# A change to a kernel

A Trainium2 kernel in Tile. Each change is traced through the code before it is run; then its result is given, and at the end why.

## The inputs

From the reference program:

~~~python
D_MODEL = 1024
BATCH = 1
SEQ = 1024
DEPTH = 1
MEM_LEN = 256
EPS = 1e-6
GM_WIDTH = D_MODEL
GM_CHUNK = 128
GM_GROUP_CH = 128
GM_GROUPS = GM_WIDTH // GM_GROUP_CH
S5_WIDTH = D_MODEL // 2
S5_GROUP_CH = 16
S5_GROUPS = S5_WIDTH // S5_GROUP_CH
S5_STATE = 64
CA_HEADS = 4
CA_HEAD_DIM = D_MODEL // CA_HEADS
FFN_HIDDEN = ((8 * D_MODEL + 3 * 256 - 1) // (3 * 256)) * 256
IN_COLS = 2 * GM_WIDTH + S5_WIDTH + 2 * D_MODEL
SPLIT_POINTS = (2 * GM_WIDTH, 2 * GM_WIDTH + S5_WIDTH, 2 * GM_WIDTH + S5_WIDTH + D_MODEL)
kernel_name = 'hybrid_gmlp_s5_memxattn_block'
~~~

The reference program's inputs, by name, type and shape:

~~~text
x: float32 [1, 1024, 1024]
mem: float32 [1, 256, 1024]
g_mix_pre: float32 [1, 1024]
w_in: float32 [1, 1024, 4608]
gm_ln_g: float32 [1, 1024]
gm_ln_b: float32 [1, 1024]
gm_w_s: float32 [1, 8, 128, 128]
gm_b_s: float32 [1, 8, 128]
s5_lam_re: float32 [1, 32, 64]
s5_lam_im: float32 [1, 32, 64]
s5_log_step: float32 [1, 32]
s5_b_re: float32 [1, 32, 64, 16]
s5_b_im: float32 [1, 32, 64, 16]
s5_c_re: float32 [1, 32, 16, 64]
s5_c_im: float32 [1, 32, 16, 64]
s5_d: float32 [1, 32, 16]
s5_w_glu: float32 [1, 512, 512]
w_br_gm: float32 [1, 1024, 1024]
w_br_s5: float32 [1, 512, 1024]
w_mix_out: float32 [1, 1024, 1024]
g_mix_post: float32 [1, 1024]
g_ca_pre: float32 [1, 1024]
g_mem: float32 [1, 1024]
ca_w_q: float32 [1, 1024, 1024]
ca_w_kv: float32 [1, 1024, 2048]
ca_w_o: float32 [1, 1024, 1024]
g_ca_post: float32 [1, 1024]
g_ffn_pre: float32 [1, 1024]
ffn_w_gu: float32 [1, 1024, 5632]
ffn_w_down: float32 [1, 2816, 1024]
g_ffn_post: float32 [1, 1024]
~~~

## The kernel

This version passes the check below. Parts that the changes do not touch are left out, as marked.

~~~python
import math
from contextlib import ExitStack
import concourse.bass as bass
import concourse.tile as tile
from concourse import mybir
from concourse._compat import with_exitstack
from concourse.masks import make_identity
F = mybir.dt.float32
R = mybir.dt.float32r
BF = mybir.dt.bfloat16
I32 = mybir.dt.int32
AF = mybir.ActivationFunctionType
ALU = mybir.AluOpType
AX = mybir.AxisListType
P = 128
D = 1024
SEQ = 1024
MEM = 256
EPS = 1e-6
NG = 32
NST = 64
CH = 16
HID = 2816
NACT = 38
NWS = 8
NRAW = 3
LOOK = 3
NCL = 4
NTAIL = 6
SIDES = ("A11", "S1", "S2", "S4", "A12", "S3", "A22")
MAGIC = 12582912.0
class Builder:
    def __init__(self, ctx, tc, ins):
        self.tc, self.nc, self.ins = tc, tc.nc, ins
        self.cp = ctx.enter_context(tc.tile_pool(name="cp", bufs=1))
        self.act = ctx.enter_context(tc.tile_pool(name="act", bufs=NACT))
        self.wr = ctx.enter_context(tc.tile_pool(name="wr", bufs=NRAW))
        self.ws = ctx.enter_context(tc.tile_pool(name="ws", bufs=NWS))
        self.pp = ctx.enter_context(tc.tile_pool(name="pp", bufs=8, space=bass.MemoryType.PSUM))
        self.dr = ctx.enter_context(tc.tile_pool(name="dr", bufs=1, space=bass.MemoryType.DRAM))
        self.jk = ctx.enter_context(tc.tile_pool(name="jk", bufs=2))
        self.stp = ctx.enter_context(tc.tile_pool(name="stp", bufs=8))
        self.now = 0
        self.queue = []
        self.plan = []
        self.nd = self.nsp = self.cur = 0
        self.live = 0
        self.raws, self.pairs = {}, {}
    def slot(self, dt=F):
        return self.act.tile([P, 1024], dt, name="act", tag="act")
    def bank(self):
        return self.pp.tile([P, 512], F, name="ps", tag="ps")
    def bg(self, gen, delay=1):
        self.queue.append([self.now + delay, gen])
    def sub(self):
        self.now += 1
        for q in list(self.queue):
            if q[0] <= self.now:
                n = next(q[1], None)
                if n is None:
                    self.queue.remove(q)
                else:
                    q[0] = self.now + n
        self.pump()
    def drain(self):
        while self.queue:
            self.sub()
    def pump(self, n=1):
        while n and self.nsp < len(self.plan) and self.live < NWS - 1 and self.nsp < self.cur + LOOK:
            self.split()
            n -= 1
    def load(self):
        while self.nd < len(self.plan) and self.nd < self.nsp + NRAW:
            src, shape = self.plan[self.nd][1:]
            t = self.wr.tile([P, 1024], F, name="wr", tag="wr")
            v = t if len(shape) == 1 else t.rearrange("p (k c) -> p k c", k=shape[0])
            self.nc.sync.dma_start(v, src)
            self.raws[self.nd] = t
            self.nd += 1
    def split(self):
        self.load()
        t = self.raws.pop(self.nsp)
        hi = self.ws.tile([P, 1024], R, name="ws", tag="ws")
        lo = self.ws.tile([P, 1024], R, name="ws", tag="ws")
        self.nc.scalar.copy(hi, t)
        self.nc.vector.tensor_tensor(out=lo, in0=t, in1=hi.bitcast(F), op=ALU.subtract)
        shape = self.plan[self.nsp][2]
# ... lines 88 to 92 left out
        self.load()
    def get(self, key):
        assert self.plan[self.cur][0] == key, (self.plan[self.cur][0], key)
        while self.nsp <= self.cur:
            assert self.live < NWS - 1
            self.split()
        self.cur += 1
        return self.pairs.pop(self.cur - 1)
    def rel(self):
        self.live -= 2
    def rsqrt_ops(self, y, v, t):
        yield lambda: self.ts(y.bitcast(I32), v.bitcast(I32), -0.5, ALU.mult, 1597463007.0, ALU.add)
        for _ in range(3):
            yield lambda: self.stt(t, y, -0.5, y, ALU.mult, ALU.mult)
            yield lambda: self.tt(t, t, v, ALU.mult)
            yield lambda: self.stt(y, t, 1.5, y, ALU.add, ALU.mult)
    def tt(self, out, a, b, op):
        self.nc.vector.tensor_tensor(out=out, in0=a, in1=b, op=op)
    def stt(self, out, a, s, b, op0, op1):
        self.nc.vector.scalar_tensor_tensor(out=out, in0=a, scalar=s, in1=b, op0=op0, op1=op1)
    def ts(self, out, a, s1, op0, s2=None, op1=None):
        if s2 is None:
            self.nc.vector.tensor_scalar(out=out, in0=a, scalar1=s1, scalar2=None, op0=op0)
        else:
            self.nc.vector.tensor_scalar(out=out, in0=a, scalar1=s1, scalar2=s2, op0=op0, op1=op1)
    def round(self, out, x, f):
        self.ts(out, x, f, ALU.mult, MAGIC, ALU.add)
        self.ts(out, out, -MAGIC, ALU.add)
# ... lines 121 to 175 left out
    def s5_params_a(self):
# ... lines 177 to 187 left out
        self.dT = self.cp.tile([CH, NG], F, name="dT", tag="dT")
# ... lines 189 to 208 left out
        tmp = self.pq[:, 576:704].rearrange("p (d g) -> p d g", d=4)
# ... lines 210 to 235 left out
        self.al, self.be = c(17), c(18)
# ... lines 237 to 245 left out
    def norm1(self, cs, sn, a, b):
        self.tt(a, cs, cs, ALU.mult)
        self.tt(b, sn, sn, ALU.mult)
        self.tt(a, a, b, ALU.add)
        self.ts(a, a, -0.5, ALU.mult, 1.5, ALU.add)
        self.tt(cs, cs, a, ALU.mult)
        self.tt(sn, sn, a, ALU.mult)
# ... lines 253 to 264 left out
        tmp = self.pq[:, 576:832].rearrange("p (i g) -> p i g", i=8)
# ... lines 266 to 330 left out
        al, be = (e.unsqueeze(2).to_broadcast([P, NG, CH]) for e in (self.al, self.be))
# ... lines 332 to 344 left out
    def s5_a(self, b):
        g = slice(4 * b, 4 * b + 4)
        S = self.s5s[b] = {}
# ... lines 348 to 377 left out
        uu = S["u"] = self.slot()
# ... lines 379 to 409 left out
        uu, bs = S["u"], S["bs"]
# ... lines 411 to 424 left out
        p1, p2 = self.bank(), self.bank()
# ... lines 426 to 444 left out
    def s5_d(self, b):
        nc, S = self.nc, self.s5s.pop(b)
        uu, cc = S["u"], S["cc"]
        py = self.bank()
# ... lines 449 to 460 left out
        yield 1
    def mm(self, ps, a, b, start, stop, more=False):
        self.nc.tensor.matmul(ps, a, b, start=start, stop=stop, skip_group_check=more)
    def mm3(self, ps, a, b, first, last, more=False):
        self.mm(ps, a[0], b[0], first, False, more)
        self.mm(ps, a[0], b[1], False, False, more)
        self.mm(ps, a[1], b[0], False, last, more)
    def put(self, dst, src):
        self.nc.scalar.copy(dst[0], src)
        self.nc.vector.tensor_tensor(out=dst[1], in0=src, in1=dst[0].bitcast(F), op=ALU.subtract)
    def put_scaled(self, dst, src, col):
        self.nc.scalar.mul(dst[0], src, col)
        self.stt(dst[1], src, col, dst[0].bitcast(F), ALU.mult, ALU.subtract)
    def pair(self):
        return self.slot(R), self.slot(R)
    def tblock(self, ps, w, c, xs, n=8, every=2):
        for k in range(n):
            self.mm3(ps, (w[0][:, k, c:c + 128], w[1][:, k, c:c + 128]), xs(k), k == 0, k == n - 1)
            if k % every == every - 1:
                self.sub()
    def nblock(self, pss, w, k0, xs, last):
        for t, ps in enumerate(pss):
            for kk in range(2):
                self.mm3(ps, xs(k0 + kk, t), (w[0][:, kk], w[1][:, kk]), k0 + kk == 0, last and kk == 1)
            self.sub()
    def rms_ops(self, st, n):
        v, y, t = st[:, 8:8 + n], st[:, 16:16 + n], st[:, 24:24 + n]
        yield lambda: self.ts(v, st[:, 0:n], 1.0 / D, ALU.mult, EPS, ALU.add)
        yield from self.rsqrt_ops(y, v, t)
    def rms(self, st, n):
        for f in self.rms_ops(st, n):
            f()
        return st[:, 16:16 + n]
    def rms_slow(self, st, n, k=4):
        for j, f in enumerate(self.rms_ops(st, n)):
            f()
            if j % k == k - 1:
                yield 1
    def newst(self):
        return self.stp.tile([P, 64], F, name="st", tag="st")
    def square(self, src, col, n=1024):
        j = self.jk.tile([P, 1024], BF, name="jk", tag="jk", bufs=1)
        self.nc.scalar.activation(out=j[:, 0:n], in_=src, func=AF.Square, accum_out=col)
    def bcast(self, src):
        t = self.slot()
        self.nc.sync.dma_start(t, src.partition_broadcast(P))
        return t
    def turn(self, xs, gi, dst, ks=range(8)):
        for k in ks:
            ps = self.bank()
            for t, x in enumerate(xs):
                self.nc.tensor.transpose(ps[:, t * 128:t * 128 + 128], x[:, k * 128:k * 128 + 128], self.ident)
            self.put_scaled(dst(k), ps[:, 0:128 * len(xs)], self.gc[:, gi * 8 + k:gi * 8 + k + 1])
            yield 1
    def halves(self):
        return [[None] * 4, [None] * 4]
    def hv(self, tt, half, k, new=False):
        if tt[half][k // 2] is None:
            assert new
            tt[half][k // 2] = self.pair()
        o = (k % 2) * 512
        return tuple(x[:, o:o + 512] for x in tt[half][k // 2])
    def consts(self):
        nc, i = self.nc, self.ins
        self.ident = self.cp.tile([P, P], F, name="ident", tag="ident")
        make_identity(nc, self.ident)
        g = self.cp.tile([32, P], F, name="grow", tag="grow")
        for j, n in enumerate(("g_mix_pre", "g_ca_pre", "g_ffn_pre", "g_mem")):
            nc.sync.dma_start(g[8 * j:8 * j + 8], i[n][0].rearrange("(k p) -> k p", p=P))
        self.gc = self.cp.tile([P, 32], F, name="gc", tag="gc")
        ps = self.bank()
        nc.tensor.transpose(ps[:, 0:32], g, self.ident[0:32, 0:32])
        nc.vector.tensor_copy(self.gc, ps[:, 0:32])
    def make_plan(self):
        i, pl = self.ins, self.plan
        T = lambda key, w, c, n=128: pl.append((key, w[:, c:c + n].rearrange("(k p) c -> p k c", p=P), (w.shape[0] // P, n)))
        N = lambda key, w, c, kp: pl.append((key, w[256 * kp:256 * kp + 256, c:c + 512].rearrange("(k p) c -> p k c", p=P), (2, 512)))
        kv, wi = i["ca_w_kv"][0], i["w_in"][0]
        for m in range(8):
            T(("k", m), kv, m * 128)
        for cb in range(2):
            for kp in range(4):
                N(("kv", cb, kp), kv, 1024 + cb * 512, kp)
        for kp in range(4):
            N(("s5", kp), wi, 2048, kp)
# ... lines 546 to 552 left out
        for m in range(4):
            T(("bs", m), i["w_br_s5"][0], m * 256, 256)
        for cb in range(2):
            for kp in range(4):
                N(("v", cb, kp), wi, 1024 + cb * 512, kp)
        for m in range(2, 8):
            T(("u", m), wi, m * 128)
        for m in range(8):
            T(("a", m), i["w_br_gm"][0], m * 128)
        for n in ("w_mix_out", "q", "ca_w_o"):
            for half in range(2):
                if n == "q":
                    for m in range(8):
                        T((n, half, m), i["ca_w_q"][0], m * 128)
                    continue
                for cb in range(2):
                    for kp in range(4):
                        N((n, half, cb, kp), i[n][0], cb * 512, kp)
        gu = i["ffn_w_gu"][0]
        for m in tuple(range(NCL)) * 2:
            T(("g", m), gu, m * 128)
            T(("uu", m), gu, HID + m * 128)
    def start(self):
        nc, i = self.nc, self.ins
        mem, x = i["mem"][0], i["x"][0]
        self.kvd = self.dr.tile([4, P, 1024], F, name="kvd", tag="kvd")
        ms = [self.slot() for _ in range(2)]
        for t, m in enumerate(ms):
            nc.sync.dma_start(m, mem[t * 128:t * 128 + 128])
        self.consts()
        self.load()
        xs = [self.slot() for _ in range(8)]
        lx = lambda half: [nc.sync.dma_start(xs[t], x[t * 128:t * 128 + 128]) for t in range(4 * half, 4 * half + 4)]
        lx(0)
        st = self.newst()
        for t, m in enumerate(ms):
            self.square(m, st[:, t:t + 1])
        self.pump()
        r = self.rms(st, 2)
        nc.scalar.mul(ms[0], ms[0], r[:, 0:1])
        self.ts(ms[1], ms[1], r[:, 1:2], ALU.mult)
        self.pump()
        mt = [self.pair(), self.pair()]
        mv = lambda k: tuple(s[:, (k % 4) * 256:(k % 4) * 256 + 256] for s in mt[k // 4])
        for _ in self.turn(ms, 3, mv):
            pass
        ms = None
        self.hT = [self.pair() for _ in range(8)]
        hs = self.hs = lambda half: lambda k: tuple(s[:, half * 512:half * 512 + 512] for s in self.hT[k])
        def xgen():
            for half in range(2):
                st = self.newst()
                for t in range(4):
                    self.square(xs[4 * half + t], st[:, t:t + 1])
                    yield 1
                if not half:
                    lx(1)
                r = self.rms(st, 4)
                for t in range(4):
                    self.ts(xs[4 * half + t], xs[4 * half + t], r[:, t:t + 1], ALU.mult)
                yield 4
                yield from self.turn(xs[4 * half:4 * half + 4], 0, hs(half))
                for t in range(4):
                    xs[4 * half + t] = None
            self.xok = True
            self.s5_load()
            self.bg(self.s5_gen(), 5)
        self.bg(xgen())
        for c in range(2):
            ks = self.slot()
            for m in range(4 * c, 4 * c + 4):
                if m % 2 == 0:
                    ps = self.bank()
                w = self.get(("k", m))
                self.tblock(ps[:, (m % 2) * 256:(m % 2) * 256 + 256], w, 0, mv, every=4)
                self.rel()
                if m % 2:
                    nc.scalar.copy(ks[:, (m % 4 - 1) * 256:(m % 4 + 1) * 256], ps)
            nc.scalar.dma_start(self.kvd[c], ks)
        vs = [self.slot(), self.slot()]
        for cb in range(2):
# ... lines 634 to 685 left out
        for half in range(2):
# ... lines 687 to 699 left out
    def gates(self):
        nc = self.nc
        self.gd = {n: self.dr.tile([8, P, 1024], F, name=n + "d", tag=n + "d") for n in ("ga", "gb", "mb")}
# ... lines 703 to 714 left out
    def u_block(self, m):
        w = self.get(("u", m))
        u = self.us[m] = self.slot()
        for half in range(2):
            ps = self.bank()
            self.tblock(ps, w, 0, self.hs(half))
            self.nc.scalar.activation(out=u[:, half * 512:half * 512 + 512], in_=ps, func=AF.Gelu_apprx_tanh)
            if half:
                self.rel()
# ... lines 724 to 750 left out
        def lg(m):
            gb[m] = self.slot()
            nc.sync.dma_start(gb[m], self.gd["gb"][m])
# ... lines 754 to 772 left out
    def tmp(self):
        return self.jk.tile([P, 512], F, name="tm", tag="tm")
    def v_phase(self):
# ... lines 776 to 780 left out
        def ln(half):
# ... lines 782 to 785 left out
            for t in range(4):
                j = self.jk.tile([P, 1024], BF, name="jk", tag="jk", bufs=1)
# ... lines 788 to 801 left out
        for cb in range(2):
# ... lines 803 to 822 left out
        def wturn():
            for h in range(2):
                ps = self.bank()
                for g in range(4):
                    o = (4 * h + g) * 128
                    nc.tensor.transpose(ps[:, g * 128:g * 128 + 128], w[:, o:o + 128], self.ident)
                nc.scalar.copy(self.wt[:, h * 512:h * 512 + 512], ps)
                yield 1
# ... lines 831 to 835 left out
        def gates(gs):
            for g in gs:
                yield from gate(g)
# ... lines 839 to 862 left out
        for _ in gate(7):
            pass
    def merge(self):
        nc = self.nc
        ld = {}
        def lg(m):
            ld[m] = (self.slot(), self.slot())
            nc.sync.dma_start(ld[m][0], self.gd["ga"][m])
            nc.sync.dma_start(ld[m][1], self.gd["mb"][m])
        lg(0)
        self.mg = self.halves()
        for m in range(8):
            if m < 7:
                lg(m + 1)
            w = self.get(("a", m))
            g, b = ld.pop(m)
            for half in range(2):
                o = slice(half * 512, half * 512 + 512)
                ps = self.bank()
                self.tblock(ps, w, 0, lambda k: tuple(s[:, o] for s in self.ygm[k]))
                self.tt(g[:, o], ps, g[:, o], ALU.mult)
                self.tt(g[:, o], g[:, o], b[:, o], ALU.add)
                self.put(self.hv(self.mg, half, m, True), g[:, o])
                if half:
                    self.rel()
        self.ygm = self.wt = self.vg = None
    def proj(self, key, src, resid, gpost, spill, gi, sink=None):
        nc = self.nc
        gB = self.bcast(gpost)
        dst = self.halves()
        def chain(half, st, os_, xr):
            self.tt(st[:, 0:4], st[:, 40:44], st[:, 44:48], ALU.add)
            yield from self.rms_slow(st, 4)
            nst = self.newst()
            for t in range(5):
                if t < 4:
                    self.stt(os_[t], os_[t], st[:, 16 + t:17 + t], gB, ALU.mult, ALU.mult)
                    self.tt(xr[t], xr[t], os_[t], ALU.add)
                if t:
                    self.square(xr[t - 1], nst[:, t - 1:t])
                    nc.scalar.dma_start(spill[4 * half + t - 1], xr[t - 1])
                yield 2
            yield from self.rms_slow(nst, 4)
            yield 1
            r = nst[:, 16:20]
            for t in range(4):
                if t % 2:
                    self.ts(os_[t], xr[t], r[:, t:t + 1], ALU.mult)
                else:
                    nc.scalar.mul(os_[t], xr[t], r[:, t:t + 1])
                yield 1
            yield 1
            if sink:
                yield from sink(half, os_)
            else:
                yield from self.turn(os_, gi, lambda k: self.hv(dst, half, k, True))
        for half in range(2):
            st = self.newst()
            if None in src[half]:
                self.drain()
            os_ = [self.slot() for _ in range(4)]
            xr = [self.slot() for _ in range(4)]
            for t in range(4):
                nc.sync.dma_start(xr[t], resid[4 * half + t])
            for cb in range(2):
                pss = [self.bank() for _ in range(4)]
                for kp in range(4):
                    w = self.get((key, half, cb, kp))
                    self.nblock(pss, w, 2 * kp, lambda k, t: tuple(s[:, t * 128:t * 128 + 128] for s in self.hv(src, half, k)), kp == 3)
                    self.rel()
                for t, ps in enumerate(pss):
                    self.square(ps, st[:, 40 + 4 * cb + t:41 + 4 * cb + t], 512)
                    nc.vector.tensor_copy(os_[t][:, cb * 512:cb * 512 + 512], ps)
            src[half] = None
            self.bg(chain(half, st, os_, xr))
        return dst
    def attention(self, hc):
        nc = self.nc
        kvs = [self.pair() for _ in range(4)]
        def lkv():
            for n in range(4):
                t = self.slot()
                nc.sync.dma_start(t, self.kvd[n])
                yield 6
                self.put(kvs[n], t)
        self.bg(lkv(), 12)
        kT = lambda h, dc: tuple(s[:, ((2 * h + dc) % 4) * 256:((2 * h + dc) % 4) * 256 + 256] for s in kvs[h // 2])
        vv = lambda mc, c: tuple(s[:, c * 128:c * 128 + 128] for s in kvs[2 + mc])
        q, o = self.halves(), self.halves()
        def qblock(half, m):
            w = self.get(("q", half, m))
            ps = self.bank()
            self.tblock(ps, w, 0, lambda k: self.hv(hc, half, k))
            self.put(self.hv(q, half, m, True), ps)
            self.rel()
        def head(half, h):
            e = self.slot()
            st = self.newst()
            ev = e.rearrange("p (t m) -> p t m", t=4)
            for b in range(2):
                ps = self.bank()
                for t in range(2):
                    for dc in range(2):
                        qq = self.hv(q, half, 2 * h + dc)
                        c = (2 * b + t) * 128
                        self.mm3(ps[:, t * 256:t * 256 + 256], tuple(s[:, c:c + 128] for s in qq), kT(h, dc), dc == 0, dc == 1)
                mx = st[:, 2 * b:2 * b + 2]
                nc.vector.tensor_reduce(out=mx, in_=ps.rearrange("p (t m) -> p t m", t=2), axis=AX.X, op=ALU.max)
                self.ts(mx, mx, -1.0 / 16, ALU.mult)
                for t in range(2):
                    k = 2 * b + t
                    nc.scalar.activation(out=ev[:, k], in_=ps[:, t * 256:t * 256 + 256], func=AF.Exp, scale=1.0 / 16,
                                         bias=st[:, k:k + 1], accum_out=st[:, 8 + k:9 + k])
                yield 1
# ... lines 977 to 981 left out
            for mc in range(2):
                ps = self.bank()
                for t in range(4):
                    c = t * 256 + mc * 128
                    nc.tensor.transpose(ps[:, t * 128:t * 128 + 128], e[:, c:c + 128], self.ident)
                self.put(tuple(s[:, mc * 512:mc * 512 + 512] for s in p), ps)
                yield 1
            yield 1
            for db in range(2):
                ps = self.bank()
                for mc in range(2):
                    self.mm3(ps, vv(mc, 2 * h + db), tuple(s[:, mc * 512:mc * 512 + 512] for s in p), mc == 0, mc == 1)
                self.put(self.hv(o, half, 2 * h + db, True), ps)
                yield 1
        def heads(half):
            def two(h):
                yield from head(half, h)
                yield from head(half, h + 2)
            self.bg(two(0))
            self.bg(two(1), 6)
        for m in range(8):
            qblock(0, m)
# ... lines 1004 to 1008 left out
        heads(1)
        return o
    def fx(self, name, k, new=False):
        tt = self.fxs.setdefault(name, [None, None])
        if tt[k // 2] is None:
            assert new
            tt[k // 2] = self.pair()
        o = (k % 2) * 512
        return tuple(x[:, o:o + 512] for x in tt[k // 2])
    def f_sink(self, half, os_):
        nc = self.nc
        f = self.ff
        f[half] = [self.slot() for _ in range(4)]
        v = lambda h, k: f[h][k // 2][:, (k % 2) * 512:(k % 2) * 512 + 512]
        names = (("11", "21"), ("12", "22"))[half]
        for k in range(8):
            ps = self.bank()
            for t, x in enumerate(os_):
                nc.tensor.transpose(ps[:, t * 128:t * 128 + 128], x[:, k * 128:k * 128 + 128], self.ident)
            nc.scalar.mul(v(half, k), ps, self.gc[:, 16 + k:17 + k])
            self.put(self.fx(names[k // 4], k % 4, True), v(half, k))
            yield 1
        os_.clear()
        if half == 0:
            return
        yield 2
        for k in range(4):
            b11, b21, b12, b22 = v(0, k), v(0, k + 4), v(1, k), v(1, k + 4)
            self.tt(b11, b12, b11, ALU.subtract)
            self.tt(b12, b22, b12, ALU.subtract)
            self.tt(b22, b22, b11, ALU.subtract)
            self.tt(b21, b21, b22, ALU.subtract)
            yield 2
            for n, b in (("T1", b11), ("T3", b12), ("T2", b22), ("T4", b21)):
                self.put(self.fx(n, k, True), b)
                yield 1
            if k % 2:
                for h in range(2):
                    f[h][k // 2] = f[h][k // 2 + 2] = None
    def f_prep(self, m, raw):
        nc = self.nc
        g, u = raw
        g0, g1, u0, u1 = g[:, 0:512], g[:, 512:1024], u[:, 0:512], u[:, 512:1024]
        def op(src):
            t = self.ws.tile([P, 1024], R, name="ws", tag="ws")
            self.live += 1
            self.put((t[:, 0:512], t[:, 512:1024]), src)
            self.ops.append(t)
        def room(n=2):
            while self.live >= NWS:
                yield 1
        s, d = self.tmp(), self.tmp()
        for n in range(7):
            if n == 1:
                self.tt(s, u0, u1, ALU.add)
            elif n == 2:
                self.tt(d, g0, u0, ALU.subtract)
            elif n == 3:
                self.tt(s, s, g0, ALU.subtract)
            elif n == 5:
                self.tt(s, g1, s, ALU.subtract)
            yield from room()
            op((g0, s, d, s, g1, s, u1)[n])
            yield 1
    def f_raw(self, m):
        gu = self.ins["ffn_w_gu"][0]
        raw = self.wr.tile([P, 1024], F, name="wr", tag="wr"), self.slot()
        for t, c in zip(raw, (m * 128, HID + m * 128)):
            self.nc.sync.dma_start(t.rearrange("p (k c) -> p k c", k=8), gu[:, c:c + 128].rearrange("(k p) c -> p k c", p=P))
        return raw
    def f_preps(self, ms):
        raw = self.f_raw(ms[0])
        for m in ms:
            nxt = self.f_raw(m + 1) if m + 1 in ms else None
            yield 1
            yield from self.f_prep(m, raw)
            raw = nxt
    def ffn(self, out):
        nc = self.nc
        nm = HID // P
        np_ = nm // 2
        actd = self.dr.tile([7 * np_ + NCL // 2, P, 512], F, name="actd", tag="actd")
        at = lambda side, j: actd[SIDES.index(side) * np_ + j]
        late = []
        def store(*new):
            while late:
                nc.scalar.dma_start(*late.pop(0))
            late.extend(new)
        def plain(m, half):
            xs = lambda k: self.fx(("11", "21", "12", "22")[2 * half + k // 4], k % 4)
            p1, p2 = self.bank(), self.bank()
            self.tblock(p1, self.get(("g", m)), 0, xs)
            t = self.slot()[:, 0:512]
            nc.scalar.activation(out=t, in_=p1, func=AF.Silu)
            self.rel()
            self.tblock(p2, self.get(("uu", m)), 0, xs)
            self.tt(t, t, p2, ALU.mult)
            self.rel()
            j = m // 2
            store((actd[7 * np_ + j] if half and m % 2 == 0 else at(("A22" if half else "A12") if m % 2 else "A11", j), t))
        def sides(e, o, z, j):
            h0, h1 = slice(0, 512), slice(512, 1024)
            self.tt(z[:, h0], e[:, h1], o[:, h1], ALU.add)
            self.tt(z[:, h1], z[:, h0], e[:, h0], ALU.subtract)
            self.tt(e[:, h1], e[:, h0], e[:, h1], ALU.subtract)
            self.tt(e[:, h0], o[:, h0], z[:, h1], ALU.subtract)
            return (at("S1", j), z[:, h0]), (at("S2", j), z[:, h1]), (at("S3", j), e[:, h1]), (at("S4", j), e[:, h0])
        def back():
            for j in range(NCL // 2):
                e, o, z = (self.slot() for _ in range(3))
                for t, l in ((e, (at("A11", j), actd[7 * np_ + j])), (o, (at("A12", j), at("A22", j)))):
                    for c in range(2):
                        nc.sync.dma_start(t[:, c * 512:c * 512 + 512], l[c])
                yield 8
                st = sides(e, o, z, j)
                yield 4
                for d in st:
                    nc.scalar.dma_start(*d)
                e = o = z = st = None
                yield 1
        def prod(ps, name, first, drop):
            while not self.ops:
                self.sub()
            w = self.ops.pop(0)
            for k in range(4):
                self.mm3(ps, (w[:, k * 128:k * 128 + 128], w[:, 512 + k * 128:640 + k * 128]), self.fx(name, k),
                         first and k == 0, k == 3, not first)
                if k == 2:
                    self.sub()
            self.live -= 1
            if drop:
                del self.fxs[name]
            self.sub()
        even = []
        def strassen(m):
            end = m == nm - 1
            b, d, e, c = (self.bank() for _ in range(4))
            o, z = self.slot(), self.slot()
            p1, p5, p7, sa = o[:, 0:512], o[:, 512:1024], z[:, 0:512], z[:, 512:1024]
            prod(b, "11", True, end)
            nc.scalar.copy(p1, b)
            prod(d, "T1", True, end)
            nc.scalar.copy(p5, d)
            prod(e, "T3", True, end)
            nc.scalar.copy(p7, e)
            prod(c, "T2", True, end)
            self.tt(p1, c, p1, ALU.add)
            self.tt(p7, p7, p5, ALU.add)
            self.tt(p7, p7, p1, ALU.add)
            prod(b, "21", False, end)
            nc.scalar.activation(out=sa, in_=b, func=AF.Silu)
            prod(d, "22", False, end)
            self.tt(p5, d, p1, ALU.add)
            nc.scalar.activation(out=p5, in_=p5, func=AF.Silu)
            prod(e, "T4", False, end)
            self.tt(p1, e, p1, ALU.add)
            self.tt(p1, p1, sa, ALU.mult)
            self.tt(p5, p5, p7, ALU.mult)
            j = m // 2
            if m % 2 == 0:
                even.append(o)
                store((at("A11", j), p1))
            else:
                store()
                store((at("A12", j), p1), (at("A22", j), p5), *sides(even.pop(), o, z, j))
        self.ops = []
        for half in range(2):
            for m in range(NCL):
                plain(m, half)
                if half and m == NCL - 2:
                    self.bg(self.f_preps(range(NCL, nm)))
        while self.ff[1][3] is not None:
            self.sub()
        del self.fxs["12"]
        ops = []
        for m in range(NCL, nm):
            if m == NCL + 1:
                self.bg(back())
            if m == nm - 1:
                self.bg(self.d_prep(actd, ops), 8)
            strassen(m)
        self.fxs = None
        store()
        self.down(ops, out)
    def d_prep(self, actd, ops):
        nc = self.nc
        np_ = HID // P // 2
        dn = self.ins["ffn_w_down"][0]
        wd, al = {}, []
        n = len(SIDES) * np_
        h = slice(0, 512), slice(512, 1024)
        A, S = ALU.add, ALU.subtract
        def lw(s):
            p, k = divmod(s, np_)
            q = {0: (0, 0), 1: (0, 1), 2: (1, 1), 4: (1, 0)}.get(p)
            if q is None:
                return
            m = 2 * k + q[0]
            if m not in wd:
                wd[m] = self.slot()
            nc.sync.dma_start(wd[m][:, h[q[1]]], dn[m * P:m * P + P, h[q[1]]])
        def la(s):
            t = self.wr.tile([P, 1024], F, name="wr", tag="wr")
            al.append(t)
            c = min(2, n - s)
            nc.sync.dma_start(t[:, 0:c * 512].rearrange("p (m c) -> p m c", m=c), actd[s:s + c].rearrange("m p c -> p m c"))
        ahead = 6
        def sums():
            for first, f in ((np_ - 2, lambda: self.tt(a[:, h[0]], a[:, h[1]], a[:, h[0]], S)),
                             (2 * np_ - 2, lambda: self.tt(a[:, h[0]], b[:, h[1]], a[:, h[0]], S)),
                             (3 * np_, lambda: self.tt(a[:, h[1]], b[:, h[1]], a[:, h[1]], S)),
                             (4 * np_ + 1, lambda: self.tt(b[:, h[0]], b[:, h[0]], a[:, h[0]], S))):
                for k in range(np_):
                    a, b = wd[2 * k], wd.get(2 * k + 1)
                    yield first + k, f
            a = b = None
            yield n, None
        todo = sums()
        nxt = None
        for s in range(ahead):
            if s < 4 and s % 2 == 0:
                la(s)
            lw(s)
        for s in range(n):
            p, k = divmod(s, np_)
            end = s >= n - NTAIL
            while (len(ops) >= NTAIL) if end else (self.live > NWS - 2 or len(ops) >= 3):
                yield 1
            m, o = ((0, 0), (0, 0), (0, 0), (1, 1), (1, 0), (0, 1), (1, 0))[p]
            src = wd[2 * k + m][:, h[o]]
            if end:
                t, w = self.slot(R), self.slot(R)
            else:
                t, w = (self.ws.tile([P, 1024], R, name="ws", tag="ws") for _ in range(2))
                self.live += 2
            x = al[0][:, h[s % 2]]
            nc.scalar.copy(w[:, h[0]], src)
            nc.scalar.copy(t[:, h[0]], x)
            if s >= np_ - 2:
# ... lines 1248 to 1264 left out
    def down(self, ops, out):
        nc = self.nc
        np_ = HID // P // 2
        h = slice(0, 512), slice(512, 1024)
        A = ALU.add
        X, Y = ([self.bank() for _ in range(4)] for _ in range(2))
        xr = [None] * 8
        def take():
            while not ops:
                self.sub()
            return ops.pop(0)
        def mm(ps, op, t, first, last, more):
            a, w = op
            self.mm3(ps, (a[:, t * 128:t * 128 + 128], a[:, 512 + t * 128:640 + t * 128]), (w[:, h[0]], w[:, h[1]]), first, last, more)
        def run(ps, first, n=np_, then=None):
            for k in range(n):
                op = take()
                for t in range(4):
                    mm(ps[t], op, t, first and k == 0, k == np_ - 1, not first)
                    if then and k == np_ - 1:
                        then(t)
                    if t % 2:
                        self.sub()
                self.live -= 2
                op = None
        def quarters():
            s = self.slot(), self.slot()
            return [s[t // 2][:, h[t % 2]] for t in range(4)]
        def each(*fs, wait=1):
            for t in range(4):
                for f in fs:
                    f(t)
                    yield wait
        def lx(ts_):
            for t in ts_:
                xr[t] = self.slot()
                nc.sync.dma_start(xr[t], self.x2d[t])
# ... lines 1302 to 1317 left out
        p1 = quarters()
        self.bg(each(lambda t: nc.scalar.copy(p1[t], X[t])))
        run(Y, True)
        p5 = quarters()
# ... lines 1322 to 1334 left out
        u3 = quarters()
        run(X, False, then=lambda t: nc.scalar.copy(u3[t], X[t]))
        st = self.newst()
        def mid():
            yield from each(lambda t: self.tt(p5[t], u3[t], p5[t], A),
                            lambda t: self.square(p5[t], st[:, 40 + t:41 + t], 512))
            self.ts(st[:, 40:44], st[:, 40:44], EPS * D, A)
            yield from each(lambda t: self.tt(p5[t], p5[t], gB[:, h[1]], ALU.mult))
        self.bg(mid())
        p1 = None
        run(X, False, np_ - NTAIL)
        o = quarters()
        tail = [take() for _ in range(NTAIL)]
        pend = None
        for t in range(4):
            for j, op in enumerate(tail):
                mm(X[t], op, t, False, j == NTAIL - 1, True)
                if j % 2:
                    self.sub()
                if j == 1 and pend:
                    pend()
            q, b = st[:, 44 + t:45 + t], st[:, 40 + t:41 + t]
# ... lines 1357 to 1365 left out
            def pend(t=t, r=r):
                x = xr[4 + t]
                y = out[(4 + t) * P:(4 + t) * P + P]
                for q, c in ((o[t], h[0]), (p5[t], h[1])):
                    self.stt(q, q, r, x[:, c], ALU.mult, A)
                    nc.sync.dma_start(y[:, c], q)
        self.drain()
        pend()
    def go(self, out):
        i = self.ins
        self.make_plan()
        self.s5s, self.yq, self.us, self.zok, self.xok = {}, {}, {}, False, False
        self.x1d = self.dr.tile([8, P, 1024], F, name="x1d", tag="x1d")
        self.x2d = self.dr.tile([8, P, 1024], F, name="x2d", tag="x2d")
        self.start()
        self.s5_in()
        self.gates()
        self.s5_out()
        self.v_phase()
        self.gm_phase()
        self.merge()
        xr = i["x"][0].rearrange("(t p) c -> t p c", p=P)
        hc = self.proj("w_mix_out", self.mg, xr, i["g_mix_post"][0], self.x1d, 1)
        self.mg = None
        o = self.attention(hc)
        self.fxs, self.ff = {}, [None, None]
        self.proj("ca_w_o", o, self.x1d, i["g_ca_post"][0], self.x2d, 2, self.f_sink)
        self.ffn(out)
@with_exitstack
def block_kernel(ctx, tc, *aps):
    ins = dict(zip(_INS, aps))
    with tc.manual_schedule():
        Builder(ctx, tc, ins).go(aps[len(_INS)][0])
_INS = ['x', 'mem', 'g_mix_pre', 'w_in', 'gm_ln_g', 'gm_ln_b', 'gm_w_s', 'gm_b_s',
        's5_lam_re', 's5_lam_im', 's5_log_step', 's5_b_re', 's5_b_im', 's5_c_re', 's5_c_im',
        's5_d', 's5_w_glu', 'w_br_gm', 'w_br_s5', 'w_mix_out', 'g_mix_post',
        'g_ca_pre', 'g_mem', 'ca_w_q', 'ca_w_kv', 'ca_w_o', 'g_ca_post',
        'g_ffn_pre', 'ffn_w_gu', 'ffn_w_down', 'g_ffn_post']
_OUTS = [((1, 1024, 1024), 'float32')]
def kernel(**inputs):
    import numpy as _np
    import concourse.bacc as _bacc
    import concourse.tile as _tile
    from concourse import mybir as _mybir
    from concourse.bass_utils import run_bass_kernel_spmd as _run
    nc = _bacc.Bacc("TRN2", target_bir_lowering=False, num_devices=1)
    arrays, args = {}, []
    for name in _INS:
        a = _np.ascontiguousarray(inputs[name])
        arrays[f"in_{name}_dram"] = a
        args.append(nc.dram_tensor(f"in_{name}_dram", a.shape, _mybir.dt.from_np(a.dtype), kind="ExternalInput").ap())
    for i, (shape, dtype) in enumerate(_OUTS):
        dt = _mybir.dt.from_np(_np.dtype(dtype))
        args.append(nc.dram_tensor(f"out_{i}_dram", shape, dt, kind="ExternalOutput").ap())
    with _tile.TileContext(nc) as tc:
        block_kernel(tc, *args)
    r = _run(nc, [arrays], core_ids=[0])
    got = tuple(r.results[0][f"out_{i}_dram"] for i in range(len(_OUTS)))
    return got[0]
~~~

## The check

Each version is built for the chip and then run in the instruction-level simulator with its race detector on. The run must end, and the outputs must be finite and agree with the reference within bounds. A version can fail by a data race, a semaphore race, a deadlock, NaN or inf, wrong values, a read of memory that it has not written, or a refusal by the build. The simulator fills memory that was never written with NaN and refuses most reads of bytes that still belong to an earlier tile. Tile gives a tile its slot at its first write; tiles of one tag take their slots in the order in which the code first writes them, while other ready work may be reordered; a deadlock over slots is found when the kernel is built.

## Change 1, to the kernel above

~~~diff
--- before.py
+++ after.py
@@ -25,7 +25,6 @@
 NWS = 8
 NRAW = 3
 LOOK = 3
-NCL = 4
 NTAIL = 6
 SIDES = ("A11", "S1", "S2", "S4", "A12", "S3", "A22")
 MAGIC = 12582912.0
@@ -568,10 +567,6 @@
                 for cb in range(2):
                     for kp in range(4):
                         N((n, half, cb, kp), i[n][0], cb * 512, kp)
-        gu = i["ffn_w_gu"][0]
-        for m in tuple(range(NCL)) * 2:
-            T(("g", m), gu, m * 128)
-            T(("uu", m), gu, HID + m * 128)
     def start(self):
         nc, i = self.nc, self.ins
         mem, x = i["mem"][0], i["x"][0]
@@ -925,6 +920,8 @@
             for t in range(4):
                 nc.sync.dma_start(xr[t], resid[4 * half + t])
             for cb in range(2):
+                if sink and half and cb:
+                    self.bg(self.f_preps())
                 pss = [self.bank() for _ in range(4)]
                 for kp in range(4):
                     w = self.get((key, half, cb, kp))
@@ -1026,7 +1023,8 @@
             for t, x in enumerate(os_):
                 nc.tensor.transpose(ps[:, t * 128:t * 128 + 128], x[:, k * 128:k * 128 + 128], self.ident)
             nc.scalar.mul(v(half, k), ps, self.gc[:, 16 + k:17 + k])
-            self.put(self.fx(names[k // 4], k % 4, True), v(half, k))
+            if names[k // 4] != "12":
+                self.put(self.fx(names[k // 4], k % 4, True), v(half, k))
             yield 1
         os_.clear()
         if half == 0:
@@ -1045,67 +1043,77 @@
             if k % 2:
                 for h in range(2):
                     f[h][k // 2] = f[h][k // 2 + 2] = None
-    def f_prep(self, m, raw):
-        nc = self.nc
+    def f_raw(self, kind, m):
+        gu = self.ins["ffn_w_gu"][0]
+        ld = lambda t, c: self.nc.sync.dma_start(t.rearrange("p (k c) -> p k c", k=8),
+                                                 gu[:, c:c + 128].rearrange("(k p) c -> p k c", p=P))
+        g, u = self.wr.tile([P, 1024], F, name="wr", tag="wr"), None
+        ld(g, m * 128)
+        if kind != "first":
+            u = self.slot()
+            ld(u, HID + m * 128)
+        if kind == "rest":
+            o, z = self.oz[m] = self.slot(), self.slot()
+            self.nc.sync.dma_start(o[:, 0:512], self.pd[m][:, 0:512])
+            self.nc.sync.dma_start(z[:, 512:1024], self.pd[m][:, 512:1024])
+        return g, u
+    def f_prep(self, kind, raw):
         g, u = raw
-        g0, g1, u0, u1 = g[:, 0:512], g[:, 512:1024], u[:, 0:512], u[:, 512:1024]
+        g0, g1 = g[:, 0:512], g[:, 512:1024]
         def op(src):
+            while self.live >= NWS:
+                yield 1
             t = self.ws.tile([P, 1024], R, name="ws", tag="ws")
             self.live += 1
             self.put((t[:, 0:512], t[:, 512:1024]), src)
             self.ops.append(t)
-        def room(n=2):
-            while self.live >= NWS:
+            yield 1
+        if kind == "first":
+            yield from op(g0)
+            yield from op(g1)
+            return
+        u0, u1 = u[:, 0:512], u[:, 512:1024]
+        s, d = self.tmp(), self.tmp()
+        self.tt(d, u0, u1, ALU.add)
+        if kind == "all":
+            yield from op(g0)
+            yield from op(d)
+            self.tt(s, d, g0, ALU.subtract)
+            yield from op(s)
+            yield from op(g1)
+        else:
+            self.tt(s, d, g0, ALU.subtract)
+            yield from op(s)
+            yield from op(d)
+        self.tt(d, g0, u0, ALU.subtract)
+        yield from op(d)
+        self.tt(s, g1, s, ALU.subtract)
+        yield from op(s)
+        yield from op(u1)
+    def f_preps(self):
+        while self.nd < len(self.plan):
+            yield 1
+        raw = self.f_raw(*self.todo[0])
+        while self.nsp < len(self.plan):
+            yield 1
+        for j, (kind, m) in enumerate(self.todo):
+            while kind != "first" and self.ff[1][3] is not None:
                 yield 1
-        s, d = self.tmp(), self.tmp()
-        for n in range(7):
-            if n == 1:
-                self.tt(s, u0, u1, ALU.add)
-            elif n == 2:
-                self.tt(d, g0, u0, ALU.subtract)
-            elif n == 3:
-                self.tt(s, s, g0, ALU.subtract)
-            elif n == 5:
-                self.tt(s, g1, s, ALU.subtract)
-            yield from room()
-            op((g0, s, d, s, g1, s, u1)[n])
+            nxt = self.f_raw(*self.todo[j + 1]) if j + 1 < len(self.todo) else None
             yield 1
-    def f_raw(self, m):
-        gu = self.ins["ffn_w_gu"][0]
-        raw = self.wr.tile([P, 1024], F, name="wr", tag="wr"), self.slot()
-        for t, c in zip(raw, (m * 128, HID + m * 128)):
-            self.nc.sync.dma_start(t.rearrange("p (k c) -> p k c", k=8), gu[:, c:c + 128].rearrange("(k p) c -> p k c", p=P))
-        return raw
-    def f_preps(self, ms):
-        raw = self.f_raw(ms[0])
-        for m in ms:
-            nxt = self.f_raw(m + 1) if m + 1 in ms else None
-            yield 1
-            yield from self.f_prep(m, raw)
+            yield from self.f_prep(kind, raw)
             raw = nxt
     def ffn(self, out):
         nc = self.nc
         nm = HID // P
         np_ = nm // 2
-        actd = self.dr.tile([7 * np_ + NCL // 2, P, 512], F, name="actd", tag="actd")
+        actd = self.dr.tile([7 * np_, P, 512], F, name="actd", tag="actd")
         at = lambda side, j: actd[SIDES.index(side) * np_ + j]
         late = []
         def store(*new):
             while late:
                 nc.scalar.dma_start(*late.pop(0))
             late.extend(new)
-        def plain(m, half):
-            xs = lambda k: self.fx(("11", "21", "12", "22")[2 * half + k // 4], k % 4)
-            p1, p2 = self.bank(), self.bank()
-            self.tblock(p1, self.get(("g", m)), 0, xs)
-            t = self.slot()[:, 0:512]
-            nc.scalar.activation(out=t, in_=p1, func=AF.Silu)
-            self.rel()
-            self.tblock(p2, self.get(("uu", m)), 0, xs)
-            self.tt(t, t, p2, ALU.mult)
-            self.rel()
-            j = m // 2
-            store((actd[7 * np_ + j] if half and m % 2 == 0 else at(("A22" if half else "A12") if m % 2 else "A11", j), t))
         def sides(e, o, z, j):
             h0, h1 = slice(0, 512), slice(512, 1024)
             self.tt(z[:, h0], e[:, h1], o[:, h1], ALU.add)
@@ -1113,19 +1121,6 @@
             self.tt(e[:, h1], e[:, h0], e[:, h1], ALU.subtract)
             self.tt(e[:, h0], o[:, h0], z[:, h1], ALU.subtract)
             return (at("S1", j), z[:, h0]), (at("S2", j), z[:, h1]), (at("S3", j), e[:, h1]), (at("S4", j), e[:, h0])
-        def back():
-            for j in range(NCL // 2):
-                e, o, z = (self.slot() for _ in range(3))
-                for t, l in ((e, (at("A11", j), actd[7 * np_ + j])), (o, (at("A12", j), at("A22", j)))):
-                    for c in range(2):
-                        nc.sync.dma_start(t[:, c * 512:c * 512 + 512], l[c])
-                yield 8
-                st = sides(e, o, z, j)
-                yield 4
-                for d in st:
-                    nc.scalar.dma_start(*d)
-                e = o = z = st = None
-                yield 1
         def prod(ps, name, first, drop):
             while not self.ops:
                 self.sub()
@@ -1140,53 +1135,69 @@
                 del self.fxs[name]
             self.sub()
         even = []
-        def strassen(m):
+        def first(m):
+            b, c = self.bank(), self.bank()
+            t = self.slot()
+            prod(b, "11", True, False)
+            nc.scalar.copy(t[:, 0:512], b)
+            prod(c, "21", True, False)
+            self.tt(t[:, 512:1024], c, t[:, 0:512], ALU.add)
+            nc.scalar.activation(out=t[:, 512:1024], in_=t[:, 512:1024], func=AF.Silu)
+            store((self.pd[m], t))
+        def block(kind, m):
             end = m == nm - 1
-            b, d, e, c = (self.bank() for _ in range(4))
-            o, z = self.slot(), self.slot()
-            p1, p5, p7, sa = o[:, 0:512], o[:, 512:1024], z[:, 0:512], z[:, 512:1024]
-            prod(b, "11", True, end)
-            nc.scalar.copy(p1, b)
-            prod(d, "T1", True, end)
-            nc.scalar.copy(p5, d)
-            prod(e, "T3", True, end)
-            nc.scalar.copy(p7, e)
-            prod(c, "T2", True, end)
-            self.tt(p1, c, p1, ALU.add)
-            self.tt(p7, p7, p5, ALU.add)
-            self.tt(p7, p7, p1, ALU.add)
-            prod(b, "21", False, end)
-            nc.scalar.activation(out=sa, in_=b, func=AF.Silu)
+            b, d = self.bank(), self.bank()
+            if kind == "all":
+                e = self.bank()
+                o, z = self.slot(), self.slot()
+                o0, o1, z0, sa = o[:, 0:512], o[:, 512:1024], z[:, 0:512], o[:, 0:512]
+                prod(b, "11", True, end)
+                nc.scalar.copy(o0, b)
+                prod(d, "T1", True, end)
+                nc.scalar.copy(o1, d)
+                prod(b, "T2", False, end)
+                nc.scalar.copy(z0, b)
+                prod(e, "21", True, end)
+                self.tt(o0, e, o0, ALU.add)
+                nc.scalar.activation(out=o0, in_=o0, func=AF.Silu)
+            else:
+                if end:
+                    del self.fxs["11"], self.fxs["21"]
+                o, z = self.oz.pop(m)
+                o0, o1, z0, sa = o[:, 0:512], o[:, 512:1024], z[:, 0:512], z[:, 512:1024]
+                prod(b, "T2", True, end)
+                self.tt(z0, b, o0, ALU.add)
+                prod(d, "T1", True, end)
+                self.tt(o1, d, o0, ALU.add)
+            prod(b, "T3", False, end)
+            self.tt(o1, b, o1, ALU.add)
             prod(d, "22", False, end)
-            self.tt(p5, d, p1, ALU.add)
-            nc.scalar.activation(out=p5, in_=p5, func=AF.Silu)
-            prod(e, "T4", False, end)
-            self.tt(p1, e, p1, ALU.add)
-            self.tt(p1, p1, sa, ALU.mult)
-            self.tt(p5, p5, p7, ALU.mult)
+            self.tt(z0, d, z0, ALU.add)
+            nc.scalar.activation(out=z0, in_=z0, func=AF.Silu)
+            prod(b, "T4", False, end)
+            if kind != "all":
+                self.tt(o0, b, o0, ALU.add)
+                self.tt(o0, o0, sa, ALU.mult)
+            else:
+                self.tt(o0, b, sa, ALU.mult)
+            self.tt(o1, o1, z0, ALU.mult)
             j = m // 2
             if m % 2 == 0:
                 even.append(o)
-                store((at("A11", j), p1))
+                store((at("A11", j), o0))
             else:
                 store()
-                store((at("A12", j), p1), (at("A22", j), p5), *sides(even.pop(), o, z, j))
-        self.ops = []
-        for half in range(2):
-            for m in range(NCL):
-                plain(m, half)
-                if half and m == NCL - 2:
-                    self.bg(self.f_preps(range(NCL, nm)))
-        while self.ff[1][3] is not None:
-            self.sub()
-        del self.fxs["12"]
+                store((at("A12", j), o0), (at("A22", j), o1), *sides(even.pop(), o, z, j))
         ops = []
-        for m in range(NCL, nm):
-            if m == NCL + 1:
-                self.bg(back())
+        for kind, m in self.todo:
+            if kind == "first":
+                first(m)
+                continue
+            while self.ff[1][3] is not None:
+                self.sub()
             if m == nm - 1:
                 self.bg(self.d_prep(actd, ops), 8)
-            strassen(m)
+            block(kind, m)
         self.fxs = None
         store()
         self.down(ops, out)
@@ -1389,6 +1400,11 @@
         self.mg = None
         o = self.attention(hc)
         self.fxs, self.ff = {}, [None, None]
+        self.ops, self.oz = [], {}
+        nm = HID // P
+        ms = [m for m in range(nm) if m % 3 != 2]
+        self.todo = [("first", m) for m in ms] + [("rest" if m in ms else "all", m) for m in range(nm)]
+        self.pd = self.dr.tile([nm, P, 1024], F, name="pd", tag="pd")
         self.proj("ca_w_o", o, self.x1d, i["g_ca_post"][0], self.x2d, 2, self.f_sink)
         self.ffn(out)
 @with_exitstack
~~~

### Trace

1. The diff, in order.
   - `NCL` goes, and with it the plan's `g`/`uu` entries.
   - `proj` starts `f_preps` in half 1, cb 1.
   - `f_sink` no longer writes "12".
   - `f_raw`/`f_prep`/`f_preps` work from `todo`. Tags are wr (3), act (38), ws (8) and tm (2). `rest` also loads `o`, `z` from DRAM `pd`.
   - `plain` and `back` go, and `actd` shrinks to 77 rows.
   - `strassen` becomes `first` (2 banks) and `block` (2 or 3 banks).
   - `go` makes `ops`, `oz`, `todo` and `pd`.

2. Algebra, `all`. The ops come out as g0, S1=u0+u1, S2=S1-g0, g1, S3=g0-u0, S4=g1-S2, u1. The products are 11, T1, T2, 21, T3, 22, T4, which pair with them in that order. Bank b holds P1, then P1+P6, then +P7, then +P4. `o0` is P1+P2 before Silu. `o1` is P5+b, which is C22. `z0` is the U2 copy plus d, which is C12. The final `o0` is b times sa, and sa is still the Silu in `o0`. Values agree with the removed formulas.

3. Algebra, `rest`. Op order is S2, S1, S3, S4, u1 and products are T2, T1, T3, 22, T4. P1 is absent from the banks but is added through `o0` into `z0`, `o1` and `o0`. The sum `o1` is P5+P1+P6+P7, the right C22. `sa` is `z[:, 512:1024]`, loaded from `pd[m][:, 512:1024]`, which `first` filled with Silu(P1+P2). This closes on values.

4. Is `pd[m]` written before it is loaded? There are 15 firsts: 0,1,3,4,...,18,19,21. `store((self.pd[m], t))` is issued one `store` call later. The load of `pd[0]` is issued at the prep of the fifteenth first. Preps lead by at most 8 ops, four firsts, so `pd[0]` has been stored long before. `pd[21]` is stored at the end of block 0 and loaded near block 19 or 20. Tile tracks the DRAM tile, so the order holds.

5. Does `oz.pop(m)` find its key? `f_raw` of item j+1 runs before the ops of item j exist, and block j consumes all of them. The key is present.

6. Is "12" read anywhere? The products use 11, 21, 22 and T1 to T4 only. For m=21 (`rest`, since 21%3=0), `del self.fxs["11"], self.fxs["21"]` follows their last use in block 20. No missing name.

7. PSUM. Each `prod` ends with stop at k=3, and a continued product has start False on a bank where its own start set the bits over all 512 columns. The PSUM page of the Trainium skill says a matmul without `first_mm` adds where the bit is set and allows a synchronised read between; Tile supplies the semaphores. No other group opens in bank b meanwhile.

8. Act slots in the first phase. `f_sink` peaks at 11, 21, 22 (12 slots), `f` (8), then T pairs: 20+8=28, -4, +8=32. `first` adds t twice (current and late), and the prefetch of `rest` 0 adds u, o, z: 37. The wait on `self.ff[1][3]` holds back the next `f_raw`. This fits 38.

9. Act slots in the block phase. Seven names of two pairs take 7*4=28. An odd block leaves `late` with `o`, `z` and the even block's `o`: 3 tiles, flushed only at the `store((at("A11", j), o0))` that ends the next block. How far ahead does `f_raw` run? `op` waits on `while self.live >= NWS`, so 8 ops can be live, the one being consumed included.

10. Trip m=8 (`all`), after 7 (`rest`), before 9 and 10 (both `rest`). In steady state one op is placed at each `prod`'s closing `sub`. At the end of block 7's fourth product one op of 7 is left plus 7 of 8, making live 8. The `sub` at k==2 of block 7's last product resumes `f_preps`: it takes j for 9 and calls `f_raw("rest", 10)`. So `u10`, `o10`, `z10` are loaded there, and `u9`, `o9`, `z9` were loaded at the start of prep 8.

11. Held when block 8 first writes `z8` at `nc.scalar.copy(z0, b)`: names 28; late o7, z7, o6 3; o8 and z8 2; o9, z9, o10, z10 4; u9, u10 2. The total is 39, against `NACT = 38`. Is u9 already free? Prep 9 has placed S2 before block 8, then S1, S3, S4 after products 11, T1, T2. `op(u1)` comes after product 21, so u9 is still held.

12. Is the count consistent with the earlier kernel? There block 6 with `back`'s second trip holds 28+3+2+3+2=38, exactly the limit. The removal of `back` gives 3 back, but two prefetched `o`, `z` pairs take 4. Other trips: m=6 and m=4 reach 37, m=5 reaches 37. Only an even `all` block goes over: m=2 if the preps have caught up by then, m=8 and m=14.

13. What could free a slot before `z8`? The late stores are `nc.scalar.dma_start`, issued after the copy on the same queue. The last read of u9 begins with a ScalarE copy, also after it. o9 to z10 are read in blocks 9 and 10, and the names in later products. In code order, the copy waits for a slot that only later ScalarE work releases. The kernel uses `manual_schedule`, so the written order is likely kept; if the builder moved the ready stores ahead, the cycle would open.

14. Remaining places. Tag tm holds s and d of one prep, released by the next prep's first writes. Tag wr holds at most three raws once the plan is loaded. `d_prep` and `down` are partly left out and not judged.

15. Weighing. Values, DRAM order and PSUM close. The slot count is the fault met first: 39 act tiles where 38 exist, with the release behind the waiting instruction. The likely outcome is a slot deadlock found at the build, the remaining doubt being reordering of the late stores.

Verdict before the run: it deadlocks (chance of passing: 30 in 100).

### Result

The version deadlocked.

~~~text
DeadlockException: Deadlock detected!
Tile act_9126 (needed by I-9176, InstTensorCopy from kernel.py::1159) is waiting for a slot of tag 'act' (without tag= or offset=, a tile's tag is its name) of pool 'act' (bufs=38); all of that tag's slots are held by act_7963, act_7964, act_7999, act_8000, act_8031, act_8032, act_8067, act_8068, act_8467, act_8468, act_8501, act_8502, act_8579, act_8580, act_8589, act_8590, act_8603, act_8604, act_8613, act_8614, act_8683, act_8732, act_8733, act_8739, act_8740, act_8753, act_8754, act_8760, act_8761, act_8842, act_8843, act_8981, act_8983, act_8984, act_9098, act_9100, act_9101, act_9125.
If the tiles on a line above must be live at the same time, raise bufs= for their tag or give some of them another tag.
  line 1436, in kernel: with _tile.TileContext(nc) as tc:
~~~

## Trying a fix

Step 11 found it, at the earliest trip of step 12: act_9126 is `z` of block 2. The tenth to last holders are act_8683, act_8842, act_8843 (late), u, o, z of 3 and 4, and act_9125; with 28 names, 38. Block 4 can likewise reach 39 at `f_raw`.

~~~diff
--- before.py
+++ after.py
@@ -1156,4 +1156,5 @@
                 prod(d, "T1", True, end)
                 nc.scalar.copy(o1, d)
+                store()
                 prod(b, "T2", False, end)
                 nc.scalar.copy(z0, b)
@@ -1170,4 +1171,5 @@
                 prod(d, "T1", True, end)
                 self.tt(o1, d, o0, ALU.add)
+                store()
             prod(b, "T3", False, end)
             self.tt(o1, b, o1, ALU.add)
~~~

The late stores now precede the `z0` copy on the scalar queue and need only vector work of the previous block. Block 2 then needs 36 tiles at `z`. The recount peaks at 38, just before the flush in blocks 8 and 14, and at 37 elsewhere in the block phase. The flush in `rest` also precedes the prefetch in block 4. The risk left is a second shortage around `d_prep`, which is partly left out, or a fault the deadlock hid. Chance of passing: 76 in 100.

The patched version passed the check.

The run confirms the cure: with the late stores ahead of the `z0` copy, the build gets past block 2 (the patched version was not run on a chip). The forecast's "peaks at 38, just before the flush in blocks 8 and 14" omits block 2, which also holds 38 there. Its ten holders beside the names are the right ones, but they are not the last ten of the list: act_8683 stands 21st, before eight tiles of the names. No run tested the `rest` hunk alone; the load in block 4 closes no cycle, so that order may be unneeded. The patch gives up part of the stores' deferral.

## Why change 1 failed

The deciding rule comes from the message: a first write waits while all 38 slots of its tag are held. It becomes a deadlock when every release lies behind the waiting instruction. Before the change `f_raw` fetched no `o` and `z`; each `strassen` took its own pair, and even with `back`'s three tiles the count stopped at the limit, so the stores could stay late.

On a chip. The build stops while the instructions are being ordered, so no program exists and nothing reaches a chip.

The trace in hindsight. Two counts in step 12, for m=4 and m=6, are too low, and its "Only an even `all` block goes over" is false with them. By step 10's own timing, `f_raw` for m=7 runs in block 4's last product and `f_raw` for m=9 in block 6's third, both before the late stores issue, so those blocks ask for 39 tiles, not 37. The write that waits there is a load on the sync queue, and the late stores are not behind it, so those trips close no cycle. Steps 10, 11 and 13 decided the case, and they hold. Step 4 puts the load of `pd[21]` a little late: by the same timing it is issued in block 18's third product, still long after the store.

Steps 10 and 11 worked the count on m=8. The build stops at the same trip shape at m=2, which step 12 had left conditional on the preps having caught up; the two full prefetches in the holder list show that they had.

Step 13's doubt, that the builder might move the late stores ahead, is settled: it did not open the cycle, and writing them ahead in the patched version did. Step 14 set aside `d_prep` and `down`, partly left out; the patched version passes with them unchanged.

To carry over. When a prefetch generator also starts to allocate the accumulator tiles of later blocks, count the pool's tag at each first write of the blocks and of the generator, with the generator as far ahead as its own limit allows and the deferred stores still unissued. Where the count passes the limit, ask whether every release lies behind the write that waits; only then is it a deadlock.
